# A change to a kernel

A Trainium2 kernel in Tile. Each change is traced through the code before it is run; then its result is given, and at the end why.

## The inputs

From the reference program:

~~~python
D_MODEL = 1024
BATCH = 1
SEQ = 512
DEPTH = 1
GRID_W = 64
CTX_LEN = 256
D_A = D_MODEL
HEAD_A = 64
H_A = D_A // HEAD_A
R_W = 64
R_A = 64
R_G = 128
SHIFT_W = 3
GN_EPS = 64e-5
D_B = D_MODEL
CHUNK = 128
G_B = 8
C_B = D_B // G_B
N_EXP = 16
CAP_FACTOR = 2
D_FF = 2 * D_MODEL
N_RWKV = 3 * D_A + 2 * R_W + 2 * R_A + R_G
N_IN = N_RWKV + 2 * D_B + 2 * D_MODEL
ALPHA = (2 * DEPTH) ** 0.25
BETA = (8 * DEPTH) ** -0.25
LN_EPS = 1e-5
kernel_name = "hybrid_rwkv7_gmlp_ecmoe_diffusion_block"
_first_inputs = setup_inputs
_narrow_inputs = setup_inputs
~~~

The reference program's inputs, by name, type and shape:

~~~text
x: float32 [1, 512, 1024]
c: float32 [1, 1024]
ctx: float32 [1, 256, 1024]
c_ctx: float32 [1024]
ada_w: float32 [1, 1024, 6144]
ada_b: float32 [1, 6144]
w_in: float32 [1, 1024, 7552]
shift_conv: float32 [1, 3, 3456]
w0: float32 [1, 2, 1024]
w2: float32 [1, 2, 64, 1024]
a0: float32 [1, 2, 1024]
a2: float32 [1, 2, 64, 1024]
g2: float32 [1, 128, 1024]
k_k: float32 [1, 1024]
k_a: float32 [1, 1024]
r_k: float32 [1, 16, 64]
lnx_g: float32 [1, 1024]
lnx_b: float32 [1, 1024]
sgu_ln_g: float32 [1, 1024]
sgu_ln_b: float32 [1, 1024]
sgu_w: float32 [1, 8, 128, 128]
sgu_b: float32 [1, 8, 128]
w_branch_a: float32 [1, 1024, 1024]
w_branch_b: float32 [1, 1024, 1024]
w_out: float32 [1, 1024, 1024]
ln1_g: float32 [1, 1024]
ln1_b: float32 [1, 1024]
router_w: float32 [1, 1024, 16]
exp_w1: float32 [1, 16, 1024, 2048]
exp_w3: float32 [1, 16, 1024, 2048]
exp_w2: float32 [1, 16, 2048, 1024]
ln2_g: float32 [1, 1024]
ln2_b: float32 [1, 1024]
~~~

## The kernel

This version passes the check below. Parts that the changes do not touch are left out, as marked.

~~~python
from contextlib import ExitStack
import concourse.bass as bass
import concourse.tile as tile
from concourse import mybir
from concourse._compat import with_exitstack
F32 = mybir.dt.float32
F32R = mybir.dt.float32r
I32 = mybir.dt.int32
AF = mybir.ActivationFunctionType
OP = mybir.AluOpType
AX = mybir.AxisListType
PSUM = bass.MemoryType.PSUM
DRAM = bass.MemoryType.DRAM
D = 1024
KT = 8
TL = 512
TC = 256
TT = TL + TC
C = 64
NCX = TC // C
NCL = TL // C
NC = NCX + NCL
NE = 16
FF = 2048
ALPHA = 2.0 ** 0.25
LN_EPS = 1e-5
GN_EPS = 64e-5
DEC = float(__import__("math").exp(-0.5))
BUFS = {"w": 3, "s": 11, "k4": 33}
PC = {}
_n = 0
for _k, _w in (("w0", 16), ("a0", 16), ("k_k", 8), ("k_a", 8), ("lnx_g", 8), ("lnx_b", 8), ("r_k", 8),
               ("shift", 81), ("ada_b", 16)):
    PC[_k] = _n
    _n += _w
NPC = _n
ROWS = ["sgu_ln_g", "sgu_ln_b", "sgu_b", "ln1_g", "ln1_b", "ln2_g", "ln2_b"]
@with_exitstack
def block_kernel(es: ExitStack, tc, x, ctx, cT, ada_w, ada_b, pc, rows, w_ch, w_vs, w2, a2, g2, sgu_w,
                 wba, wbb, w_out, rw, e1, e3, e2, out):
    nc = tc.nc
    V, S, G, PE, SY = nc.vector, nc.scalar, nc.gpsimd, nc.tensor, nc.sync
    cp = es.enter_context(tc.tile_pool(name="const", bufs=1))
    sm = es.enter_context(tc.tile_pool(name="small", bufs=2))
    big = es.enter_context(tc.tile_pool(name="big", bufs=1))
    pp = es.enter_context(tc.tile_pool(name="ps", bufs=8, space=PSUM))
    dp = es.enter_context(tc.tile_pool(name="dr", bufs=1, space=DRAM))
    es.enter_context(tc.manual_schedule())
    cnt = [0]
    def nm(p):
        cnt[0] += 1
        return f"{p}{cnt[0]}"
    def T(shape, name="t", dt=F32, tag="k4"):
        return big.tile(shape, dt, name=nm(name), tag=tag, bufs=BUFS[tag])
    def P(name="p"):
        return pp.tile([128, 512], F32, name=nm(name), tag="ps")
    def mm(o, l, r, start=True, stop=True):
        PE.matmul(o, l, r, start=start, stop=stop, skip_group_check=True)
    def mm3(o, l, r, start, stop):
        mm(o, l[0], r[0], start, False)
        mm(o, l[0], r[1], False, False)
        mm(o, l[1], r[0], False, stop)
    cTt = cp.tile([128, KT, 2], F32, name="cTt")
    SY.dma_start(cTt, cT)
    pcol = cp.tile([128, NPC], F32, name="pcol")
    SY.dma_start(pcol, pc)
    def col(name, i):
        j = PC[name] + i
        return pcol[:, j:j + 1]
    jp = T([128, 128], "jp", I32)
    G.iota(jp, pattern=[[1, 128]], base=0, channel_multiplier=-1)
    ident = cp.tile([128, 128], F32, name="ident")
    V.tensor_scalar(ident, jp, 0.0, None, op0=OP.is_equal)
    bones = cp.tile([128, 128], F32, name="bones")
    V.memset(bones, 0.0)
    V.memset(bones[0:64, 0:64], 1.0)
    V.memset(bones[64:128, 64:128], 1.0)
    jd = T([128, 64], "jd", I32)
    js = T([128, 64], "js", I32)
# ... lines 80 to 82 left out
    mS = cp.tile([128, 64], F32, name="mS")
    mF = cp.tile([128, 64], F32, name="mF")
    mR = cp.tile([128, 64], F32, name="mR")
    V.tensor_scalar(mS, jd, 0.0, None, op0=OP.is_gt)
    V.tensor_scalar(mF, jd, 0.0, None, op0=OP.is_ge)
    V.tensor_scalar(mR, js, 63.0, None, op0=OP.is_lt)
    rmask = T([128, TT], "rmask")
    G.memset(rmask, 1.0)
    G.memset(rmask[:, ::C], 0.0)
    iotas = cp.tile([128, 64], F32, name="iotas")
    G.iota(iotas, pattern=[[1, 64]], base=0, channel_multiplier=0, allow_small_or_imprecise_dtypes=True)
    omka = cp.tile([128, KT], F32, name="omka")
    V.tensor_scalar(omka, pcol[:, PC["k_a"]:PC["k_a"] + 8], -1.0, 1.0, op0=OP.mult, op1=OP.add)
    gC = cp.tile([128, 2, NC, KT], F32, name="gC")
    def rstd(v, n, eps):
        a = sm.tile([128, n], F32, name=nm("rv"), tag=f"rv{n}")
        y = sm.tile([128, n], F32, name=nm("ry"), tag=f"ry{n}")
        t = sm.tile([128, n], F32, name=nm("rt"), tag=f"rt{n}")
        V.tensor_scalar(a, v, eps, None, op0=OP.add)
        S.activation(t, a, AF.Sqrt)
        V.reciprocal(y, t)
        V.tensor_mul(t, y, y)
        V.tensor_mul(t, t, a)
        V.tensor_scalar(t, t, -0.5, 1.5, op0=OP.mult, op1=OP.add)
        V.tensor_mul(y, y, t)
        return y
    def ln_stats(xt, mv):
        st = sm.tile([128, 2, 6], F32, name=nm("st"), tag="st")
        for h in range(2):
            V.bn_stats(st[:, h, :], xt[:, h * 512:h * 512 + 512])
        V.bn_aggr(mv, st)
    def split(t, shape, eng=None):
        h = T(shape, "H", F32R)
        l = T(shape, "L", F32R)
        S.activation(h, t, AF.Copy)
        (eng or G).tensor_tensor(l, t, h.bitcast(F32), OP.subtract)
        return h, l
    class WStream:
        def __init__(self, srcs, ahead=3, pre=1, eng=None):
            self.srcs, self.ahead, self.pre, self.eng = srcs, ahead, pre, eng
            self.raw, self.hl, self.plain = {}, {}, ()
            self.nl = self.ns = 0
        def load_to(self, n):
            while self.nl < min(n, len(self.srcs)):
                t = T([128, 1024], "w", tag="w")
                SY.dma_start(t, self.srcs[self.nl])
                self.raw[self.nl] = t
                self.nl += 1
        def split_to(self, n):
            while self.ns < min(n, len(self.srcs)):
                self.load_to(self.ns + 1)
                if self.ns not in self.plain:
                    self.hl[self.ns] = split(self.raw.pop(self.ns), [128, 1024], self.eng)
                self.ns += 1
        def get(self, n):
            self.load_to(n + 1 + self.ahead)
            self.split_to(n + 1 + self.pre)
            return self.hl.pop(n)
        def take(self, n):
            self.load_to(n + 1 + self.ahead)
            return self.raw.pop(n)
    sP = cp.tile([128, KT, 32], F32, name="sP")
    V.memset(sP, 0.0)
    S.activation(sP[:, :, 0:2], cTt, AF.Silu)
    md = cp.tile([128, 2, KT, 2], F32, name="md")
    adab_col = pcol[:, PC["ada_b"]:PC["ada_b"] + 16].rearrange("p (a b) -> p a b", a=2)
    xts = []
    mv6 = cp.tile([128, 6, 2], F32, name="mv6")
    for i in range(6):
        xt = T([128, D], "x")
        SY.dma_start(xt, ctx[i * 128:(i + 1) * 128, :] if i < 2 else x[(i - 2) * 128:(i - 1) * 128, :])
        xts.append(xt)
    def ada_load(n, tag="k4"):
        ws = []
        for q in range(4):
            w = T([128, 2, 512], "adaw", tag=tag)
            SY.dma_start(w, ada_w[:, 2 * q:2 * q + 2, n * 512:(n + 1) * 512])
            ws.append(w)
        return ws
    def ada_chunk(ws):
        p = P("ada")
        for k in range(KT):
            g = k % 4
            mm(p[32 * g:32 * g + 32, :], sP[:, k, :], ws[k // 2][:, k % 2, :], start=(k < 4), stop=(k >= 4))
        a = T([128, 512], "adao")
        S.activation(a, p, AF.Copy)
        return a
    aw = [ada_load(n) for n in range(4)]
    for i in range(6):
        ln_stats(xts[i], mv6[:, i, :])
    r6 = rstd(mv6[:, :, 1], 6, LN_EPS)
    for i in range(6):
        V.tensor_scalar(xts[i], xts[i], mv6[:, i, 0:1], r6[:, i:i + 1], op0=OP.subtract, op1=OP.mult)
    for n in range(4):
        a = ada_chunk(aw[n])
        p = P("adt")
        for b in range(4):
            PE.transpose(p[:, b * 128:b * 128 + 128], a[:, b * 128:b * 128 + 128], ident)
        which, b0 = divmod(n * 4, 8)
        dst = md[:, which, b0:b0 + 4, :]
        V.tensor_reduce(dst, p.rearrange("p (b g m) -> p b m g", b=4, g=4)[:, :, 0:2, :], AX.X, OP.add)
        V.tensor_tensor(dst, dst, adab_col[:, which, b0:b0 + 4, None].to_broadcast([128, 4, 2]), OP.add)
        if which == 1:
            V.tensor_scalar(dst, dst, 1.0, None, op0=OP.add)
    zorder = [24, 25, 26]
    for ct in range(KT):
        zorder += [8 + ct, 16 + ct, ct]
    zorder += [27 + g for g in range(8)]
    wsrc = [w_ch[t].rearrange("p k n -> p (k n)") for t in zorder]
    ZV = 27
    wsrc[ZV:ZV] = [w_vs[n, :, 2 * q:2 * q + 2, :].rearrange("p a b -> p (a b)") for n in range(2) for q in range(4)]
    ZU = ZV + 8
    ZG = ZU + 8
    plain = set()
    for j in range(KT):
        wsrc += [t.rearrange("p k n -> p (k n)") for t in (w_ch[43 + j], wbb[j], w_ch[35 + j])]
        for k in range(4 * j, 4 * j + 4):
            plain.add(len(wsrc))
            wsrc.append(ada_w[:, k % 8, 2048 + (k // 8) * 1024:3072 + (k // 8) * 1024])
    zw = WStream(wsrc, ahead=2, pre=1)
    zw.plain = plain
    zw.load_to(3)
    w2p, a2p = [], []
    for d in range(2):
        for lst, src, nme in ((w2p, w2, "w2p"), (a2p, a2, "a2p")):
            t = T([128, D], nme)
            G.memset(t[64 - 64 * d:128 - 64 * d, :], 0.0)
            SY.dma_start(t[64 * d:64 * d + 64, :], src[d])
            lst.append(t)
    zw.split_to(1)
    hL = [[T([128, 2, TL], "hL", F32R, tag="s") for _ in range(4)] for _ in range(2)]
    hC = [[T([128, 4, TC], "hC", F32R) for _ in range(2)] for _ in range(2)]
    def hl(k):
        return hL[0][k // 2][:, k % 2, :], hL[1][k // 2][:, k % 2, :]
    def hc(k):
        return hC[0][k // 4][:, k % 4, :], hC[1][k // 4][:, k % 4, :]
    for k in range(KT):
        for (dst, i0, n, j) in ((hl(k), 2, 4, 0), (hc(k), 0, 2, 1)):
            p = P("ht")
            w = n * 128
            for i in range(n):
                PE.transpose(p[:, i * 128:i * 128 + 128], xts[i0 + i][:, k * 128:k * 128 + 128], ident)
            t = T([128, TL], "hf")
            V.tensor_scalar(t[:, :w], p[:, :w], md[:, 1, k, j:j + 1], md[:, 0, k, j:j + 1], op0=OP.mult, op1=OP.add)
            S.activation(dst[0], t[:, :w], AF.Copy)
            G.tensor_tensor(dst[1], t[:, :w], dst[0].bitcast(F32), OP.subtract)
    def zmm(w, want_ctx):
        wh, wl = (t.rearrange("p (k n) -> p k n", k=KT) for t in w)
        pl = P("zl")
        pc_ = P("zc") if want_ctx else None
        for k in range(KT):
            st, sp = k == 0, k == KT - 1
            hh, hlo = hl(k)
            mm(pl, wh[:, k, :], hh, st, False)
            mm(pl, wh[:, k, :], hlo, False, False)
            if want_ctx:
                ch_, cl = hc(k)
                mm(pc_[:, :TC], wh[:, k, :], ch_, st, False)
                mm(pc_[:, :TC], wh[:, k, :], cl, False, False)
                mm(pc_[:, :TC], wl[:, k, :], ch_, False, sp)
            mm(pl, wl[:, k, :], hh, False, sp)
        return pl, pc_
    def shifted(n, want_ctx, name):
        t = zorder[n]
        pl, pc_ = zmm(zw.get(n), want_ctx)
        o = T([128, TT if want_ctx else TL], name)
        w0c, w1c, w2c = (col("shift", i * 27 + t) for i in range(3))
        for (pz, off, n) in ((pc_, 0, TC), (pl, TC if want_ctx else 0, TL)):
            if pz is None:
                continue
            S.activation(o[:, off:off + n], pz[:, :n], AF.Identity, scale=w1c)
            V.scalar_tensor_tensor(o[:, off + 1:off + n], pz[:, 0:n - 1], w0c, o[:, off + 1:off + n],
                                   op0=OP.mult, op1=OP.add)
            V.scalar_tensor_tensor(o[:, off:off + n - 1], pz[:, 1:n], w2c, o[:, off:off + n - 1],
                                   op0=OP.mult, op1=OP.add)
        return o
    dwt = shifted(0, True, "dw")
    S.activation(dwt, dwt, AF.Tanh)
    dat = shifted(1, True, "da")
    sdg = cp.tile([128, TL], F32, name="sdg")
    dg = shifted(2, False, "dg")
    S.activation(sdg, dg, AF.Sigmoid)
    Ad_ = dp.tile([2, KT, 128, NC, C], F32, name="Ald")
    Rd_ = dp.tile([2, KT, 128, NCL, C], F32, name="Rhd")
    Xd_ = dp.tile([2, KT, 128, NC, 2, C], F32, name="Xkd")
    Vd = [dp.tile([TT, D], F32, name=f"Vd{d}") for d in range(2)]
    Bd = dp.tile([KT, 128, TL], F32, name="Bd")
    spills = []
    def flush():
        for a, b in spills:
            SY.dma_start(a, b)
        spills.clear()
    def ch(ap):
        return ap.rearrange("p (c n) -> p c n", n=C)
    def both(l, r):
        p1, p2 = P("b1"), P("b2")
        mm(p1, l, r[:, TC:TT])
        mm(p2[:, :TC], l, r[:, 0:TC])
        return ((p2[:, :TC], slice(0, TC)), (p1, slice(TC, TT)))
    st_ = {}
    def z_k(ct):
        s = st_[ct] = {}
        s["k"] = shifted(3 + 3 * ct, True, "kt")
        s["sq"] = T([128, TT], "sq")
        S.activation(s["sq"], s["k"], AF.Square, scale=col("k_k", ct))
    def z_v(ct):
        vt = st_[ct]["v"] = shifted(4 + 3 * ct, True, "vt")
        vr = st_[ct]["vr"] = T([128, TT], "vr")
        V.tensor_copy(vr.rearrange("p (a b) -> p a b", b=128), vt.rearrange("p (a b) -> p a b", b=128)[:, :, ::-1])
    def z_r(ct):
        st_[ct]["r"] = shifted(5 + 3 * ct, False, "rt")
    def prep_a(ct):
        s = st_[ct]
        cs = slice(ct * 128, ct * 128 + 128)
        for d in range(2):
            s["a", d] = T([128, TT], "a")
            s["g", d] = T([128, TT], "sg")
            for p, sl_ in both(a2p[d][:, cs], dat):
                S.activation(s["a", d][:, sl_], p, AF.Sigmoid, bias=col("a0", d * 8 + ct))
            for p, sl_ in both(w2p[d][:, cs], dwt):
                S.activation(s["g", d][:, sl_], p, AF.Sigmoid, bias=col("w0", d * 8 + ct))
        rs = s["sq"]
        pr = both(bones, rs)
        for p, sl_ in pr:
            V.tensor_scalar(rs[:, sl_], p, 1e-12, None, op0=OP.max)
        S.activation(rs, rs, AF.Ln)
        S.activation(rs, rs, AF.Exp, scale=-0.5)
        V.scalar_tensor_tensor(rs, s["k"], col("k_k", ct), rs, op0=OP.mult, op1=OP.mult)
        s["kk"] = rs
    def prep_v(ct):
        s = st_[ct]
        cs = slice(ct * 128, ct * 128 + 128)
        for d, src in enumerate((s["v"], s.pop("vr"))):
            vs = T([128, 6, 128], "vs")
            for lo, n in ((0, 4), (4, 2)):
                p = P("vT")
                for i in range(n):
                    t0 = (lo + i) * 128
                    PE.transpose(p[:, i * 128:i * 128 + 128], src[:, t0:t0 + 128], ident)
                S.activation(vs[:, lo:lo + n, :], p[:, :n * 128].rearrange("p (a b) -> p a b", a=n), AF.Copy)
            spills.append((Vd[d][:, cs].rearrange("(a p) n -> p a n", p=128), vs))
    def prep_b(ct, d):
        s = st_[ct]
        kt, rt, kk, a, sg = s["k"], s["r"], s["kk"], s["a", d], s["g", d]
        def rv(ap):
            return ap[:, ::-1] if d else ap
        kd = T([128, TT], "kd")
        V.tensor_scalar(kd, a, col("k_a", ct), omka[:, ct:ct + 1], op0=OP.mult, op1=OP.add)
        V.tensor_mul(kd, kd, kt)
        G.tensor_mul(a, a, kk)
        L = T([128, TT], "L")
        V.tensor_tensor_scan(L, rmask, rv(sg), 0.0, OP.mult, OP.add)
        Ge = T([128, NC, C + 1], "Ge")
        G.memset(Ge[:, :, 0:1], 1.0)
        S.activation(Ge[:, :, 1:], ch(L), AF.Exp, scale=-DEC)
        S.activation(L, L, AF.Exp, scale=DEC)
        V.tensor_copy(gC[:, d, :, ct], Ge[:, :, C])
        if d == 0:
            rk = T([128, TL], "rk")
            V.scalar_tensor_tensor(rk, rt, col("r_k", ct), kd[:, TC:], op0=OP.mult, op1=OP.mult)
            s["rk"] = rk
        ro = T([128, NCL, C], "ro")
        if d == 0:
            G.tensor_mul(ro, Ge[:, NCX:, 1:], ch(rt))
        else:
            G.tensor_mul(ro, Ge[:, 0:NCL, 0:C][:, ::-1, ::-1], ch(rt))
        V.tensor_mul(sg, L, rv(kd))
        V.tensor_mul(L, L, rv(a))
        al = T([128, NC, C], "al")
        V.tensor_mul(al, Ge[:, :, 0:C], ch(rv(kk)) if d == 0 else ch(kk)[:, ::-1, ::-1])
        spills.append((Ad_[d, ct], al))
        spills.append((Rd_[d, ct], ro))
        for e in range(2):
            h = slice(e * 64, e * 64 + 64)
            spills.append((Xd_[d, ct, h, :, e, :], ch(L)[h]))
            spills.append((Xd_[d, ct, h, :, 1 - e, :], ch(sg)[h]))
    def prep_bonus(ct):
        s = st_[ct]
        pb = P("bon")
        mm(pb, bones, s["rk"])
        bo = T([128, TL], "bo")
        V.tensor_mul(bo, pb, s["v"][:, TC:])
        spills.append((Bd[ct], bo))
    vg = []
    def z_vs(n, i):
        if i == 0:
            st_["ws"] = [zw.get(ZV + 4 * n + q) for q in range(4)]
        if n == 0:
            vg.append(T([128, D], "vg"))
        p = P("zv")
        for k in range(KT):
            hh, hlo = (t[:, i * 128:i * 128 + 128] for t in hl(k))
            wh, wl = (t.rearrange("p (a b) -> p a b", a=2)[:, k % 2, :] for t in st_["ws"][k // 2])
            mm3(p, (hh, hlo), (wh, wl), k == 0, k == KT - 1)
        S.activation(vg[i][:, n * 512:n * 512 + 512], p, AF.Gelu)
    for ct in range(KT):
        z_k(ct)
        if ct > 0:
            prep_a(ct - 1)
            prep_v(ct - 1)
        z_v(ct)
        if ct > 0:
            prep_b(ct - 1, 0)
        z_r(ct)
        if ct > 0:
            prep_bonus(ct - 1)
            prep_b(ct - 1, 1)
            st_.pop(ct - 1)
        flush() if ct > 1 else None
    prep_a(KT - 1)
    prep_v(KT - 1)
    for i in range(4):
        z_vs(0, i)
    prep_b(KT - 1, 0)
    prep_bonus(KT - 1)
    prep_b(KT - 1, 1)
    st_.pop(KT - 1)
    zw.eng = V
    for i in range(4):
        z_vs(1, i)
    flush()
    st_.pop("ws")
    steps = [(0, s) for s in range(NCX)] + [(1, s) for s in range(NCL)]
    nst = len(steps)
    def cidx(si, d):
        lat, s = steps[si]
        n = NCL if lat else NCX
        return lat, (n - 1 - s if d else s)
    def uidx(si, d):
        lat, c = cidx(si, d)
        c += NCX if lat else 0
        return NC - 1 - c if d else c
    Asd = dp.tile([nst // 2, 2, 2, 2, 2, KT, 32, 32], F32, name="Asd")
    Xsd = dp.tile([nst // 2, 2, 2, 2, 2, KT, 32, 32], F32, name="Xsd")
    Xpd = dp.tile([nst // 2, 2, 2, 2, KT, 32, 32], F32, name="Xpd")
    tmpi = [cp.tile([128, 256], F32, name=f"tmpi{i}") for i in range(2)]
    AL, XX, AP_, TP, X1, BK, RO, UV, SV = {}, {}, {}, {}, {}, {}, {}, {}, {}
    def halves(e):
        return (slice(0, 64), slice(64, 128)) if e == 0 else (slice(64, 128), slice(0, 64))
    def prep_load(si):
        for d in range(2):
            u = uidx(si, d)
            al = T([128, 2, KT, C], "al")
            xx = T([128, KT, 2, C], "xx")
            for e in range(2):
                own, oth = halves(e)
                G.memset(al[oth, e], 0.0)
                SY.dma_start(al[own, e], Ad_[d, :, own, u, :].rearrange("c p n -> p c n"))
            SY.dma_start(xx.rearrange("p c s n -> p c (s n)"),
                         Xd_[d, :, :, u].rearrange("c p s n -> p c (s n)"))
            AL[si, d], XX[si, d] = al, xx
    def prep(si, d):
# ... lines 435 to 438 left out
        for b in range(2):
# ... lines 440 to 444 left out
            for e in range(2):
                own, oth = halves(e)
                S.activation(ap[own, cc, :], p[own, :, e, :], AF.Copy)
                V.tensor_tensor(al[oth, e, cc, :], p[oth, :, e, :],
                                mS[oth, None, :].to_broadcast([64, 4, C]), OP.mult)
    def wave_out(si):
        w, s = divmod(si, 2)
        av = AP_[si].rearrange("p d c i -> p (d c) i")
        for e in range(2):
            for h in range(2):
                r0 = e * 64 + h * 32
                SY.dma_start(Asd[w, h, s, e].rearrange("d c j i -> j (d c) i"), av[r0:r0 + 32, :, h * 32:h * 32 + 32])
    RS = 6
    inv = {"gen": None}
    def pump(n):
        while n > 0 and inv["gen"] is not None:
            if next(inv["gen"], None) is None:
                inv["gen"] = None
            n -= 1
    def rank1(eng, Dt, X, tm, r0, j, m):
        n = 31 - j
        tv = tm[:, :m * n].rearrange("p (m i) -> p m i", m=m)
        eng.tensor_tensor(tv, Dt[:, j, None, j + 1:].to_broadcast([128, m, n]),
                          X[:, 0:m, j:j + 1].to_broadcast([128, m, n]), OP.mult)
        eng.tensor_tensor(X[:, 0:m, j + 1:], X[:, 0:m, j + 1:], tv, OP.subtract)
    def wave(w):
        Dt = T([128, 32, 32], "Dt")
        SY.dma_start(Dt, Asd[w].rearrange("h s e d c j i -> (h s e d c) j i"))
        X = T([128, 32, 32], "Xt")
        xa, xb = X[:, :RS], X[:, RS:]
        G.memset(X, 0.0)
        G.memset(X.rearrange("p a b -> p (a b)")[:, ::33], 1.0)
        for j in range(RS, 31):
            rank1(G, Dt, xb, tmpi[1], RS, j, j + 1 - RS)
        def gen():
            for j in range(31):
                rank1(V, Dt, xa, tmpi[0], 0, j, min(j + 1, RS))
                yield 1
        inv["gen"] = gen()
        inv["t"] = (w, Dt, X)
    def wave_done():
        pump(99)
        w, Dt, X = inv.pop("t")
        V.tensor_copy(Dt[0:64], X[0:64].rearrange("p m i -> p i m"))
        SY.dma_start(Xsd[w].rearrange("h s e d c m i -> (h s e d c) m i"), X)
        SY.dma_start(Xpd[w].rearrange("s e d c m i -> (s e d c) m i"), Dt[0:64])
    st_tp = {}
    def wave_in(si):
        w, s = divmod(si, 2)
        tp, x1 = st_tp["tp", si % 4], st_tp["x1", si % 2]
        TP[si], X1[si] = tp, x1
        tv = tp.rearrange("p d c i -> p (d c) i")
        for e in range(2):
            for h in range(2):
                r0 = e * 64 + h * 32
                SY.dma_start(tv[r0:r0 + 32, :, h * 32:h * 32 + 32], Xsd[w, h, s, e].rearrange("d c m i -> m (d c) i"))
            SY.dma_start(x1[e * 64:e * 64 + 32, e].rearrange("p d c i -> p (d c) i"),
                         Xpd[w, s, e].rearrange("d c m i -> m (d c) i"))
    def statics():
        for i in range(4):
            st_tp["tp", i] = T([128, 2, KT, C], "tp", tag="s")
            G.memset(st_tp["tp", i], 0.0)
        for i in range(2):
            st_tp["x1", i] = T([128, 2, 2, KT, 32], "x1", tag="s")
            G.memset(st_tp["x1", i], 0.0)
        st_tp["o1"] = T([128, 2, 2, KT, 32], "o1", tag="s")
        G.memset(st_tp["o1"], 0.0)
        for d in range(2):
            st_tp["zn", d] = T([128, 2, KT, C], "zn", tag="s")
            G.memset(st_tp["zn", d], 0.0)
    def row(i, tag="k4"):
        t = T([128, D], "row", tag=tag)
        SY.dma_start(t, rows[i:i + 1, :].to_broadcast([128, D]))
        return t
    sg_g, sg_b, sb_r = row(0), row(1), row(2)
    swt = T([128, 8, 128], "swt")
    SY.dma_start(swt, sgu_w)
    mv4 = cp.tile([128, 4, 2], F32, name="mv4")
    for i in range(4):
        ln_stats(vg[i], mv4[:, i, :])
    r4 = rstd(mv4[:, :, 1], 4, LN_EPS)
    for i in range(4):
        V.tensor_scalar(vg[i], vg[i], mv4[:, i, 0:1], r4[:, i:i + 1], op0=OP.subtract, op1=OP.mult)
        V.tensor_mul(vg[i], vg[i], sg_g)
        V.tensor_add(vg[i], vg[i], sg_b)
    ysH = [T([128, 2, TL], "ysH", F32R) for _ in range(4)]
    ysL = [T([128, 2, TL], "ysL", F32R) for _ in range(4)]
    ug = {}
    def u_z(g):
        pl, _ = zmm(zw.get(ZU + g), False)
        ug[g] = T([128, TL], "u")
        S.activation(ug[g], pl, AF.Gelu)
    def u_s(g):
        p = P("sgu")
        for i in range(4):
            mm(p[:, i * 128:i * 128 + 128], vg[i][:, g * 128:g * 128 + 128], swt[:, g, :])
        t = T([128, 4, 128], "sgt")
        V.tensor_tensor(t, p.rearrange("p (a b) -> p a b", a=4),
                        sb_r[:, None, g * 128:g * 128 + 128].to_broadcast([128, 4, 128]), OP.add)
        u = ug.pop(g)
        V.tensor_mul(u, t.rearrange("p a b -> p (a b)"), u)
        H, L = ysH[g // 2][:, g % 2, :], ysL[g // 2][:, g % 2, :]
        S.activation(H, u, AF.Copy)
        G.tensor_tensor(L, u, H.bitcast(F32), OP.subtract)
    for g in range(9):
        if g < 8:
            u_z(g)
        if g > 0:
            u_s(g - 1)
    Md = dp.tile([KT, 128, TL], F32, name="Md")
    Gd = dp.tile([KT, 128, TL], F32, name="Gd")
    Mo = dp.tile([4, 128, D], F32, name="Mo")
    adb = T([128, D], "adb")
    G.memset(adb, 0.0)
    ones = T([128, 128], "ones")
    G.memset(ones, 1.0)
    late = {}
    def ada_part(k, w):
        wi, k = divmod(k, 8)
        if k == 0:
            SY.dma_start(adb[0:1, :], ada_b[2 * wi:2 * wi + 2, :].rearrange("a n -> (a n)")[None, :])
            late["a"] = T([128, D], "adacc")
        a = late["a"]
        V.scalar_tensor_tensor(a, w, sP[:, k, 0:1], adb if k == 0 else a, op0=OP.mult, op1=OP.add)
    def ada_row(wi):
        a = late.pop("a")
        m = T([128, D], "mod")
        for h in range(2):
            hs = slice(h * 512, h * 512 + 512)
            p = P("adr")
            mm(p, ones, a[:, hs])
            S.activation(m[:, hs], p, AF.Identity, bias=1.0 if wi == 2 else 0.0)
        spills.append((Mo[wi], m))
    prep_load(0)
    prep_load(1)
    for j in range(KT):
        z0 = ZG + 7 * j
        pl, _ = zmm(zw.get(z0), False)
        gs = T([128, TL], "gs")
        S.activation(gs, pl, AF.Sigmoid)
        wh, wl = (t.rearrange("p (k n) -> p k n", k=KT) for t in zw.get(z0 + 1))
        p = P("bb")
        for k in range(KT):
            mm3(p, (wh[:, k, :], wl[:, k, :]), (ysH[k // 2][:, k % 2, :], ysL[k // 2][:, k % 2, :]), k == 0, k == KT - 1)
        V.tensor_mul(gs, gs, p)
        pl, _ = zmm(zw.get(z0 + 2), False)
        ga = T([128, TL], "ga")
        S.activation(ga, pl, AF.Sigmoid)
        flush()
        for k in range(4):
            ada_part(4 * j + k, zw.take(z0 + 3 + k))
        spills.append((Md[j], gs))
        spills.append((Gd[j], ga))
        if j == 1:
            for s in range(2):
                for d in range(2):
                    prep(s, d)
        if j == 2:
            wave_out(0)
            wave_out(1)
            wave(0)
        if j > 3:
            pump(8)
        if j % 2:
            ada_row(j // 2)
    flush()
    statics()
    wave_done()
    wave_in(0)
    wave_in(1)
    def level(si):
        ap, tp, x1, o1 = AP_.pop(si), TP[si], X1.pop(si), st_tp["o1"]
        for d in range(2):
            p = P("l1")
            pv = p[:, :256].rearrange("p (c n) -> p c n", n=32)
            for e in range(2):
                r0 = e * 64 + 32
                for ct in range(KT):
                    mm(pv[r0:r0 + 32, ct], ap[:, d, ct, 32:64], x1[:, e, d, ct, :])
            for e in range(2):
# ... lines 625 to 635 left out
    def vload(dst, si, d):
        lat, c = cidx(si, d)
        t0 = (TC if lat else 0) + (c ^ d) * C
        src = Vd[d][t0:t0 + C, :].rearrange("t (c e n) -> t c e n", c=KT, e=2)
        SY.dma_start(dst[64:128, 0], src[:, :, 0, :])
        SY.dma_start(dst[0:64, 1], src[:, :, 1, :])
    def sv_load(si):
        for d in range(2):
            SV[si, d] = T([128, 2, KT, C], "sv")
            vload(SV[si, d], si, d)
    def uv_load(si):
        for d in range(2):
            lat, c = cidx(si, d)
            UV[si, d] = T([128, 2, KT, C], "uv")
            vload(UV[si, d], si, d)
            if lat:
                ro = RO[si, d] = T([128, 2, KT, C], "ro")
                for e in range(2):
                    own, oth = halves(e)
                    G.memset(ro[oth, e], 0.0)
                    SY.dma_start(ro[own, e], Rd_[d, :, own, c, :].rearrange("c p n -> p c n"))
    def keys_t(si):
        for d in range(2):
            bk = BK[si, d] = T([128, KT, 2, C], "bk")
            xx = XX[si, d]
            for b in range(2):
                p = P("bk")
                for q in range(4):
                    PE.transpose(p[:, q * 128:q * 128 + 128], xx[:, 4 * b + q].rearrange("p s n -> p (s n)"), ident)
                S.activation(bk[:, 4 * b:4 * b + 4], p.rearrange("p (c e n) -> p c e n", c=4, e=2), AF.Copy)
    yt = [None] * 4
    QS = {}
    def zed(si, d):
        al, sv, zn = AL.pop((si, d)), SV[si, d], st_tp["zn", d]
        zp = P("zp").rearrange("p (c n) -> p c n", c=KT)
        for e in range(2):
            for ct in range(KT):
                mm(zp[halves(e)[0], ct], al[:, e, ct, :], sv[:, e, ct, :])
        S.activation(zn[0:64, 0], zp[0:64], AF.Copy, scale=-1.0)
        S.activation(zn[64:128, 1], zp[64:128], AF.Copy, scale=-1.0)
    def you(si, d):
        tp, uv, zn = TP[si][:, d], UV[si, d], st_tp["zn", d]
        up = P("up").rearrange("p (c n) -> p c n", c=KT)
        for e in range(2):
            for ct in range(KT):
                mm(up[halves(e)[0], ct], tp[:, ct, :], zn[:, e, ct, :])
        S.activation(uv[0:64, 0], up[0:64], AF.Copy)
        S.activation(uv[64:128, 1], up[64:128], AF.Copy)
    def state(si, d):
        bk, sv, uv, svn = BK.pop((si, d)), SV[si, d], UV[si, d], SV[si + 1, d]
        u = uidx(si, d)
        sp = P("sp").rearrange("p (c n) -> p c n", c=KT)
        for e in range(2):
            for ct in range(KT):
                mm(sp[halves(e)[0], ct], bk[:, ct, e, :], uv[:, e, ct, :])
        for e in range(2):
            own, _ = halves(e)
            V.tensor_tensor(svn[own, e], sp[own], sv[own, e], OP.add)
            V.tensor_tensor(svn[own, e], svn[own, e], gC[own, d, u, :, None].to_broadcast([64, KT, C]), OP.mult)
    def query(si, d):
        xx, ro = XX.pop((si, d)), RO[si, d]
        qs = QS[si, d] = T([128, 2, KT, C], "qs", tag="w")
        mq = mR if d else mF
        for b in range(2):
            p = P("qs").rearrange("p (c e n) -> p e c n", c=4, e=2)
            for q in range(4):
                ct = 4 * b + q
                mm(p[:, :, q], xx[:, ct].rearrange("p s n -> p (s n)"), ro[:, :, ct, :])
            for e in range(2):
                V.tensor_tensor(qs[:, e, 4 * b:4 * b + 4, :], p[:, e], mq[:, None, :].to_broadcast([128, 4, C]), OP.mult)
    def why(si, d):
        lat, c = cidx(si, d)
# ... lines 708 to 783 left out
    YA, MG = {}, {}
    HALF = ((1, 2), (0, 3))
    def gnorm(i):
        yv = yt[i].rearrange("p (h n) -> p h n", n=64)
        mu = sm.tile([128, 16], F32, name=nm("gm"), tag="gm")
        vr = sm.tile([128, 16], F32, name=nm("gv"), tag="gv")
        V.tensor_reduce(mu, yv, AX.X, OP.add)
        V.tensor_scalar(mu, mu, 1.0 / 64, None, op0=OP.mult)
        V.tensor_tensor(yv, yv, mu[:, :, None].to_broadcast([128, 16, 64]), OP.subtract)
        sq = T([128, 16, 64], "gsq")
        S.activation(sq, yv, AF.Square)
        V.tensor_reduce(vr, sq, AX.X, OP.add)
        V.tensor_scalar(vr, vr, 1.0 / 64, None, op0=OP.mult)
        rg = rstd(vr, 16, GN_EPS)
        V.tensor_tensor(yv, yv, rg[:, :, None].to_broadcast([128, 16, 64]), OP.mult)
    def readout(half):
        H = [T([128, 4, 256], "yAH", F32R) for _ in range(2)]
        L = [T([128, 4, 256], "yAL", F32R) for _ in range(2)]
        YA[half] = (H, L)
        for o, i in enumerate(HALF[half]):
            bo = T([128, KT, 128], "bo")
            SY.dma_start(bo, Bd[:, :, i * 128:i * 128 + 128].rearrange("c p n -> p c n"))
            for b in range(2):
                p = P("yT").rearrange("p (a n) -> p a n", a=4)
                pg = P("gg").rearrange("p (a n) -> p a n", a=4)
                t = T([128, 4, 128], "yf")
                for q in range(4):
                    ct = 4 * b + q
                    PE.transpose(p[:, q, :], yt[i][:, ct * 128:ct * 128 + 128], ident)
                    mm(pg[:, q, :], st_tp["g2"][:, ct * 128:ct * 128 + 128], sdg[:, i * 128:i * 128 + 128])
                for q in range(4):
                    ct = 4 * b + q
                    S.activation(t[:, q, :], p[:, q, :], AF.Identity, scale=col("lnx_g", ct), bias=col("lnx_b", ct))
                V.tensor_add(t, t, bo[:, 4 * b:4 * b + 4, :])
                V.tensor_mul(t, t, pg)
                hd, ld = H[b][:, :, o * 128:o * 128 + 128], L[b][:, :, o * 128:o * 128 + 128]
                S.activation(hd, t, AF.Copy)
                V.tensor_tensor(ld, t, hd.bitcast(F32), OP.subtract)
    def branch_a(half):
        H, L = YA.pop(half)
        gb = []
        for src in (Gd, Md):
            for b in range(2):
                t = T([128, 4, 256], "gb")
                for o, i in enumerate(HALF[half]):
                    SY.dma_start(t[:, :, o * 128:o * 128 + 128],
                                 src[4 * b:4 * b + 4, :, i * 128:i * 128 + 128].rearrange("c p n -> p c n"))
                gb.append(t)
        aws = WStream([wba[j].rearrange("p k n -> p (k n)") for j in range(KT)], ahead=2, pre=1)
        mH = [T([128, 4, 256], "mgH", F32R) for _ in range(2)]
        mL = [T([128, 4, 256], "mgL", F32R) for _ in range(2)]
        MG[half] = (mH, mL)
        for j in range(KT):
            wh, wl = (t.rearrange("p (k n) -> p k n", k=KT) for t in aws.get(j))
            p = P("ba")[:, :256]
            for k in range(KT):
                mm3(p, (wh[:, k, :], wl[:, k, :]), (H[k // 4][:, k % 4, :], L[k // 4][:, k % 4, :]), k == 0, k == KT - 1)
            t = T([128, 256], "mt")
            V.tensor_mul(t, gb[j // 4][:, j % 4, :], p)
            V.tensor_add(t, t, gb[2 + j // 4][:, j % 4, :])
            hd = mH[j // 4][:, j % 4, :]
            S.activation(hd, t, AF.Copy)
            V.tensor_tensor(mL[j // 4][:, j % 4, :], t, hd.bitcast(F32), OP.subtract)
    x1t, h2t = {}, {}
    aff = cp.tile([128, 4, NE], F32, name="aff")
    def norm(t, g, b, eg, eb):
        mv = sm.tile([128, 2], F32, name=nm("mv"), tag="mv")
        ln_stats(t, mv)
        r = rstd(mv[:, 1:2], 1, LN_EPS)
        return mv, r
    def out_proj(half):
        mH, mL = MG.pop(half)
        R = st_tp
        for o, i in enumerate(HALF[half]):
            xr_ = T([128, D], "xr")
            SY.dma_start(xr_, x[i * 128:(i + 1) * 128, :])
            t = T([128, D], "x1")
            for n in range(2):
                ns = slice(n * 512, n * 512 + 512)
                p = P("yx")
                for k in range(KT):
                    l = tuple(m[k // 4][:, k % 4, o * 128:o * 128 + 128] for m in (mH, mL))
                    wh, wl = R["wo"][k]
                    mm3(p, l, (wh[:, ns], wl[:, ns]), k == 0, k == KT - 1)
                V.tensor_mul(t[:, ns], p, R["gt1"][:, ns])
            V.scalar_tensor_tensor(t, xr_, ALPHA, t, op0=OP.mult, op1=OP.add)
            mv, r = norm(t, None, None, None, None)
            V.tensor_scalar(t, t, mv[:, 0:1], r, op0=OP.subtract, op1=OP.mult)
            V.tensor_mul(t, t, R["l1g"])
            V.tensor_add(t, t, R["l1b"])
            x1t[i] = t
            h = T([128, D], "h2")
            mv, r = norm(t, None, None, None, None)
            V.tensor_scalar(h, t, mv[:, 0:1], r, op0=OP.subtract, op1=OP.mult)
            V.tensor_mul(h, h, R["sc2"])
            V.tensor_add(h, h, R["sh2"])
            h2t[i] = h
    def router(i):
# ... lines 882 to 891 left out
        mx = sm.tile([128, 1], F32, name=nm("mx"), tag="mx")
        V.tensor_reduce(mx, p[:, :NE], AX.X, OP.max, negate=True)
        sme = sm.tile([128, 1], F32, name=nm("sme"), tag="sme")
        S.activation(aff[:, i, :], p[:, :NE], AF.Exp, bias=mx, accum_out=sme)
        V.reciprocal(sme, sme)
        V.tensor_scalar(aff[:, i, :], aff[:, i, :], sme, None, op0=OP.mult)
        p = P("aT")
        PE.transpose(p[:NE, :128], aff[:, i, :], ident)
        V.tensor_copy(st_tp["affT"][:, i * 128:i * 128 + 128], p[:NE, :128])
    for si in range(nst):
        run_step(si)
        if si == nst - 3:
            st_tp["g2"] = T([128, D], "g2", tag="s")
            SY.dma_start(st_tp["g2"], g2)
            for i in HALF[0]:
                gnorm(i)
        if si == nst - 2:
            readout(0)
    for i in HALF[1]:
        gnorm(i)
    branch_a(0)
    wos = WStream([w_out[k * 128:(k + 1) * 128, :] for k in range(KT)])
    wos.load_to(3)
    readout(1)
    st_tp["wo"] = [wos.get(k) for k in range(KT)]
    st_tp["gt1"] = T([128, D], "gt1", tag="s")
    SY.dma_start(st_tp["gt1"], Mo[0])
    st_tp["l1g"], st_tp["l1b"] = row(3, "s"), row(4, "s")
    st_tp["sh2"] = T([128, D], "sh2", tag="s")
    SY.dma_start(st_tp["sh2"], Mo[1])
    st_tp["sc2"] = T([128, D], "sc2", tag="s")
    SY.dma_start(st_tp["sc2"], Mo[2])
    st_tp["rw"] = T([128, KT, NE], "rw", tag="s")
    SY.dma_start(st_tp["rw"], rw)
    affT = st_tp["affT"] = T([NE, TL], "affT", tag="s")
    out_proj(0)
    branch_a(1)
    for i in HALF[0]:
# ... lines 930 to 934 left out
    m8 = cp.tile([NE, 8], F32, name="m8")
    V.tensor_copy(wk, affT)
    for _ in range(8):
# ... lines 938 to 941 left out
    V.tensor_scalar(wk, wk, 0.0, None, op0=OP.is_lt)
    slot = T([NE, TL], "slot")
    V.tensor_tensor_scan(slot, on16, wk, 0.0, OP.mult, OP.add)
    V.tensor_mul(slot, slot, wk)
    V.tensor_scalar(slot, slot, -1.0, None, op0=OP.add)
    sl = cp.tile([128, 4, NE], F32, name="sl")
    oh, og = [], []
    for i in range(4):
# ... lines 950 to 953 left out
        V.tensor_tensor(o, iotas[:, None, :].to_broadcast([128, NE, 64]),
                        sl[:, i, :, None].to_broadcast([128, NE, 64]), OP.is_equal)
        oh.append(o)
    for i in range(4):
        o2 = T([128, NE, 64], "og")
        G.tensor_tensor(o2, oh[i], aff[:, i, :, None].to_broadcast([128, NE, 64]), OP.mult)
        og.append(o2)
    xe = {}
    def gather(e0):
        t = T([128, KT, 128], "xe", tag="s")
        for b in range(2):
            p = P("xe")
            for q in range(4):
                k = 4 * b + q
                for i in range(4):
                    mm(p[:, q * 128:q * 128 + 128], h2t[i][:, k * 128:k * 128 + 128],
                       oh[i][:, e0:e0 + 2, :].rearrange("p e s -> p (e s)"), start=(i == 0), stop=(i == 3))
            S.activation(t[:, 4 * b:4 * b + 4, :], p.rearrange("p (a b) -> p a b", a=4), AF.Copy)
        for j in range(2):
            xe[e0 + j] = t[:, :, j * 64:j * 64 + 64]
    acc = [T([128, D], "acc") for _ in range(4)]
    gather(0)
    for e in range(NE):
        if e % 2 == 1 and e + 1 < NE:
            gather(e + 1)
        X = xe[e]
# ... lines 980 to 987 left out
        for hf in range(2):
            pn = [P("hh") for _ in range(2)]
            for k in range(KT):
# ... lines 991 to 994 left out
                for n in range(2):
                    ns = slice(n * 512, n * 512 + 512)
                    mm(pn[n][0:64], X[:, k, :], wa[:, ns], start=(k == 0), stop=(k == KT - 1))
                    mm(pn[n][64:128], X[:, k, :], wb[:, ns], start=(k == 0), stop=(k == KT - 1))
            for n in range(2):
                hd = T([64, 2, 512], "hd", tag="s")
                S.activation(hd[:, 0, :], pn[n][0:64], AF.Silu)
                V.tensor_tensor(hd[:, 1, :], hd[:, 0, :], pn[n][64:128], OP.mult)
                p = P("hT")
                for q in range(4):
# ... lines 1005 to 1007 left out
        py = P("ye")
# ... lines 1009 to 1032 left out
        V.scalar_tensor_tensor(acc[i], x1t[i], ALPHA, acc[i], op0=OP.mult, op1=OP.add)
# ... lines 1034 to 1041 left out
    def pcols(a):
        return np.ascontiguousarray(a).reshape(-1, 128).T
    def blocks(w):
        k, n = w.shape
        return np.ascontiguousarray(w.reshape(k // 128, 128, n // 128, 128).transpose(2, 1, 0, 3))
    w_in = g["w_in"][0]
    nr = 3456
    w_ch = np.concatenate([w_in[:, :nr + 1024], w_in[:, nr + 2048:]], axis=1)
    w_vs = w_in[:, nr + 1024:nr + 2048]
    ada_w = g["ada_w"][0]
    ada_b = g["ada_b"][0]
# ... lines 1053 to 1079 left out
def kernel(**inputs):
# ... lines 1081 to 1085 left out
    for name, a in _layout(inputs).items():
        a = np.ascontiguousarray(a)
        arrays[f"in_{name}"] = a
        args.append(nc.dram_tensor(f"in_{name}", a.shape, mybir.dt.from_np(a.dtype), kind="ExternalInput").ap())
    o = nc.dram_tensor("out_0_dram", (512, 1024), F32, kind="ExternalOutput").ap()
# ... lines 1091 to 1095 left out
~~~

## The check

Each version is built for the chip and then run in the instruction-level simulator with its race detector on. The run must end, and the outputs must be finite and agree with the reference within bounds. A version can fail by a data race, a semaphore race, a deadlock, NaN or inf, wrong values, a read of memory that it has not written, or a refusal by the build. The simulator fills memory that was never written with NaN and refuses most reads of bytes that still belong to an earlier tile. Tile gives a tile its slot at its first write; tiles of one tag take their slots in the order in which the code first writes them, while other ready work may be reordered; a deadlock over slots is found when the kernel is built.

## Change 1, to the kernel above

~~~diff
--- before.py
+++ after.py
@@ -26,7 +26,7 @@
 LN_EPS = 1e-5
 GN_EPS = 64e-5
 DEC = float(__import__("math").exp(-0.5))
-BUFS = {"w": 3, "s": 11, "k4": 33}
+BUFS = {"w": 3, "s": 11, "k4": 35}
 PC = {}
 _n = 0
 for _k, _w in (("w0", 16), ("a0", 16), ("k_k", 8), ("k_a", 8), ("lnx_g", 8), ("lnx_b", 8), ("r_k", 8),
@@ -118,9 +118,9 @@
         (eng or G).tensor_tensor(l, t, h.bitcast(F32), OP.subtract)
         return h, l
     class WStream:
-        def __init__(self, srcs, ahead=3, pre=1, eng=None):
+        def __init__(self, srcs, ahead=3, pre=1, eng=None, plain=None):
             self.srcs, self.ahead, self.pre, self.eng = srcs, ahead, pre, eng
-            self.raw, self.hl, self.plain = {}, {}, ()
+            self.raw, self.hl, self.plain = {}, {}, plain or {}
             self.nl = self.ns = 0
         def load_to(self, n):
             while self.nl < min(n, len(self.srcs)):
@@ -128,19 +128,22 @@
                 SY.dma_start(t, self.srcs[self.nl])
                 self.raw[self.nl] = t
                 self.nl += 1
-        def split_to(self, n):
-            while self.ns < min(n, len(self.srcs)):
-                self.load_to(self.ns + 1)
-                if self.ns not in self.plain:
-                    self.hl[self.ns] = split(self.raw.pop(self.ns), [128, 1024], self.eng)
-                self.ns += 1
+        def step(self):
+            n = self.ns
+            self.load_to(n + 1 + self.ahead)
+            t = self.raw.pop(n)
+            if n in self.plain:
+                self.plain[n](t)
+            else:
+                self.hl[n] = split(t, [128, 1024], self.eng)
+            self.ns += 1
         def get(self, n):
-            self.load_to(n + 1 + self.ahead)
-            self.split_to(n + 1 + self.pre)
+            while self.ns <= n:
+                self.step()
+            want = self.pre
+            while self.ns < len(self.srcs) and len(self.hl) < 1 + want:
+                self.step()
             return self.hl.pop(n)
-        def take(self, n):
-            self.load_to(n + 1 + self.ahead)
-            return self.raw.pop(n)
     sP = cp.tile([128, KT, 32], F32, name="sP")
     V.memset(sP, 0.0)
     S.activation(sP[:, :, 0:2], cTt, AF.Silu)
@@ -193,14 +196,15 @@
     wsrc[ZV:ZV] = [w_vs[n, :, 2 * q:2 * q + 2, :].rearrange("p a b -> p (a b)") for n in range(2) for q in range(4)]
     ZU = ZV + 8
     ZG = ZU + 8
-    plain = set()
+    plain, late = {}, {"row": [], "wi": 0}
     for j in range(KT):
-        wsrc += [t.rearrange("p k n -> p (k n)") for t in (w_ch[43 + j], wbb[j], w_ch[35 + j])]
-        for k in range(4 * j, 4 * j + 4):
-            plain.add(len(wsrc))
-            wsrc.append(ada_w[:, k % 8, 2048 + (k // 8) * 1024:3072 + (k // 8) * 1024])
-    zw = WStream(wsrc, ahead=2, pre=1)
-    zw.plain = plain
+        for q, t in enumerate((w_ch[43 + j], wbb[j], w_ch[35 + j])):
+            wsrc.append(t.rearrange("p k n -> p (k n)"))
+            for k in range(4 * j + (0, 1, 3)[q], 4 * j + (1, 3, 4)[q]):
+                plain[len(wsrc)] = lambda w, k=k: ada_part(k, w)
+                wsrc.append(ada_w[:, k % 8, 2048 + (k // 8) * 1024:3072 + (k // 8) * 1024])
+    ZG1, ZG2, ZGN = 2, 5, 7
+    zw = WStream(wsrc, ahead=2, pre=2, plain=plain)
     zw.load_to(3)
     w2p, a2p = [], []
     for d in range(2):
@@ -209,7 +213,7 @@
             G.memset(t[64 - 64 * d:128 - 64 * d, :], 0.0)
             SY.dma_start(t[64 * d:64 * d + 64, :], src[d])
             lst.append(t)
-    zw.split_to(1)
+    zw.step()
     hL = [[T([128, 2, TL], "hL", F32R, tag="s") for _ in range(4)] for _ in range(2)]
     hC = [[T([128, 4, TC], "hC", F32R) for _ in range(2)] for _ in range(2)]
     def hl(k):
@@ -297,10 +301,15 @@
         for d in range(2):
             s["a", d] = T([128, TT], "a")
             s["g", d] = T([128, TT], "sg")
-            for p, sl_ in both(a2p[d][:, cs], dat):
-                S.activation(s["a", d][:, sl_], p, AF.Sigmoid, bias=col("a0", d * 8 + ct))
-            for p, sl_ in both(w2p[d][:, cs], dwt):
-                S.activation(s["g", d][:, sl_], p, AF.Sigmoid, bias=col("w0", d * 8 + ct))
+        for o, lst, src, bias in (("a", a2p, dat, "a0"), ("g", w2p, dwt, "w0")):
+            for d in range(2):
+                p = P("b1")
+                mm(p, lst[d][:, cs], src[:, TC:])
+                S.activation(s[o, d][:, TC:], p, AF.Sigmoid, bias=col(bias, d * 8 + ct))
+            p = P("b2")
+            for d in range(2):
+                mm(p[:, d * TC:d * TC + TC], lst[d][:, cs], src[:, :TC])
+                S.activation(s[o, d][:, :TC], p[:, d * TC:d * TC + TC], AF.Sigmoid, bias=col(bias, d * 8 + ct))
         rs = s["sq"]
         pr = both(bones, rs)
         for p, sl_ in pr:
@@ -313,7 +322,7 @@
         s = st_[ct]
         cs = slice(ct * 128, ct * 128 + 128)
         for d, src in enumerate((s["v"], s.pop("vr"))):
-            vs = T([128, 6, 128], "vs")
+            vs = T([128, 6, 128], "vs", tag="s")
             for lo, n in ((0, 4), (4, 2)):
                 p = P("vT")
                 for i in range(n):
@@ -377,6 +386,9 @@
         S.activation(vg[i][:, n * 512:n * 512 + 512], p, AF.Gelu)
     for ct in range(KT):
         z_k(ct)
+        if ct > 1:
+            prep_bonus(ct - 2)
+            st_.pop(ct - 2)
         if ct > 0:
             prep_a(ct - 1)
             prep_v(ct - 1)
@@ -385,10 +397,10 @@
             prep_b(ct - 1, 0)
         z_r(ct)
         if ct > 0:
-            prep_bonus(ct - 1)
             prep_b(ct - 1, 1)
-            st_.pop(ct - 1)
         flush() if ct > 1 else None
+    prep_bonus(KT - 2)
+    st_.pop(KT - 2)
     prep_a(KT - 1)
     prep_v(KT - 1)
     for i in range(4):
@@ -397,7 +409,6 @@
     prep_bonus(KT - 1)
     prep_b(KT - 1, 1)
     st_.pop(KT - 1)
-    zw.eng = V
     for i in range(4):
         z_vs(1, i)
     flush()
@@ -516,6 +527,20 @@
         t = T([128, D], "row", tag=tag)
         SY.dma_start(t, rows[i:i + 1, :].to_broadcast([128, D]))
         return t
+    Mo = dp.tile([4, 128, D], F32, name="Mo")
+    adb = T([128, D], "adb")
+    G.memset(adb, 0.0)
+    ones = T([128, 128], "ones")
+    G.memset(ones, 1.0)
+    def ada_part(k, w):
+        wi, k = divmod(k, 8)
+        if k == 0:
+            SY.dma_start(adb[0:1, :], ada_b[2 * wi:2 * wi + 2, :].rearrange("a n -> (a n)")[None, :])
+            late["a"] = T([128, D], "adacc")
+        a = late["a"]
+        V.scalar_tensor_tensor(a, w, sP[:, k, 0:1], adb if k == 0 else a, op0=OP.mult, op1=OP.add)
+        if k == 7:
+            late["row"].append(a)
     sg_g, sg_b, sb_r = row(0), row(1), row(2)
     swt = T([128, 8, 128], "swt")
     SY.dma_start(swt, sgu_w)
@@ -553,21 +578,8 @@
             u_s(g - 1)
     Md = dp.tile([KT, 128, TL], F32, name="Md")
     Gd = dp.tile([KT, 128, TL], F32, name="Gd")
-    Mo = dp.tile([4, 128, D], F32, name="Mo")
-    adb = T([128, D], "adb")
-    G.memset(adb, 0.0)
-    ones = T([128, 128], "ones")
-    G.memset(ones, 1.0)
-    late = {}
-    def ada_part(k, w):
-        wi, k = divmod(k, 8)
-        if k == 0:
-            SY.dma_start(adb[0:1, :], ada_b[2 * wi:2 * wi + 2, :].rearrange("a n -> (a n)")[None, :])
-            late["a"] = T([128, D], "adacc")
-        a = late["a"]
-        V.scalar_tensor_tensor(a, w, sP[:, k, 0:1], adb if k == 0 else a, op0=OP.mult, op1=OP.add)
     def ada_row(wi):
-        a = late.pop("a")
+        a = late["row"].pop(0)
         m = T([128, D], "mod")
         for h in range(2):
             hs = slice(h * 512, h * 512 + 512)
@@ -578,21 +590,20 @@
     prep_load(0)
     prep_load(1)
     for j in range(KT):
-        z0 = ZG + 7 * j
+        z0 = ZG + ZGN * j
+        zw.eng = V
         pl, _ = zmm(zw.get(z0), False)
         gs = T([128, TL], "gs")
         S.activation(gs, pl, AF.Sigmoid)
-        wh, wl = (t.rearrange("p (k n) -> p k n", k=KT) for t in zw.get(z0 + 1))
+        wh, wl = (t.rearrange("p (k n) -> p k n", k=KT) for t in zw.get(z0 + ZG1))
         p = P("bb")
         for k in range(KT):
             mm3(p, (wh[:, k, :], wl[:, k, :]), (ysH[k // 2][:, k % 2, :], ysL[k // 2][:, k % 2, :]), k == 0, k == KT - 1)
         V.tensor_mul(gs, gs, p)
-        pl, _ = zmm(zw.get(z0 + 2), False)
+        pl, _ = zmm(zw.get(z0 + ZG2), False)
         ga = T([128, TL], "ga")
         S.activation(ga, pl, AF.Sigmoid)
         flush()
-        for k in range(4):
-            ada_part(4 * j + k, zw.take(z0 + 3 + k))
         spills.append((Md[j], gs))
         spills.append((Gd[j], ga))
         if j == 1:
@@ -605,8 +616,9 @@
             wave(0)
         if j > 3:
             pump(8)
-        if j % 2:
-            ada_row(j // 2)
+        if late["row"]:
+            ada_row(late["wi"])
+            late["wi"] += 1
     flush()
     statics()
     wave_done()
@@ -911,7 +923,7 @@
         gnorm(i)
     branch_a(0)
     wos = WStream([w_out[k * 128:(k + 1) * 128, :] for k in range(KT)])
-    wos.load_to(3)
+    wos.step()
     readout(1)
     st_tp["wo"] = [wos.get(k) for k in range(KT)]
     st_tp["gt1"] = T([128, D], "gt1", tag="s")
~~~

### Trace

**1. Hunks in order.**
- `BUFS["k4"]` goes 33 → 35.
- `WStream`: `plain` becomes a dict of callbacks. `step`/`get` replace `split_to`/`take`.
- `wsrc`: the four ada slices of each j are interleaved at positions 1, 3, 4, 6 of 7. `pre=2`, offsets 2, 5, 7.
- `zw.step()` replaces `zw.split_to(1)`.
- `prep_a`: the two context halves share one PSUM tile "b2".
- `vs` moves from tag "k4" to tag "s".
- `prep_bonus` and `st_.pop` run one iteration later.
- `zw.eng = V` moves into the j loop.
- `Mo`, `adb`, `ones` and `ada_part` move ahead of the SGU. Finished rows queue in `late["row"]`.
- `wos.step()` replaces `wos.load_to(3)`.

**2. Space.** The largest visible tiles of w, s and k4 are 1024 fp32, 4096 B. Slots are 3+11+35 = 49, so 200704 B.
Visible const tiles: cTt 64, pcol 169 columns 676, ident and bones 1024, three masks 768, iotas 256, omka 32, gC 768, sP 1024, md 128, mv6 48, sdg 2048, tmpi 2048, mv4 32, aff 256, m8 32, sl 256. The sum is 9460, about 9504 with padding to 32 B.
Small tiles: rv/ry/rt for n = 6, 4, 16, 1 come to 480, st 64, gm and gv 128, mv, mx and sme 96. That is 768, doubled 1536.
The total is 211744 B. The Trainium skill's SBUF page gives about 208 KiB usable per partition, 212992 B. About 1.2 KiB is left. Omitted lines could hold a further const tile; on the printed lines it fits.

**3. Indices of the stream.** For one j: weight at 0, ada 4j at 1, weight at 2, ada 4j+1 and 4j+2 at 3 and 4, weight at 5, ada 4j+3 at 6. This agrees with `ZG1, ZG2, ZGN = 2, 5, 7`. `lambda w, k=k` binds k at creation.

**4. Is `ada_part` defined before a callback runs?** After `get(ZU+5)`, `hl` holds ZU+6 and ZU+7. `get(ZU+6)` splits ZG. `get(ZU+7)` starts with {ZU+7, ZG}, runs ZG+1 as a callback and then splits ZG+2. That is the first callback, inside the SGU loop; `def ada_part`, `adb` and its memset stand before it. The z_vs calls stop well short of ZG.

**5. Do all 32 parts and four rows happen?** At j=1, `get(ZG+12)` needs three entries and steps past ZG+13, which is k=7; `late["row"]` gains row 0 and `ada_row(0)` runs in that iteration. k=15 is at ZG+27, passed at j=3; k=23 at j=5. At j=7, `get(ZG+54)` holds one entry and steps to the end, ZG+55, k=31. `late["wi"]` therefore runs 0 to 3, and the `flush()` after the loop stores the last `Mo`. The next accumulator replaces `late["a"]` only after the old tile has been appended to the list. The overwrite of `adb[0:1, :]` follows a read by the earlier k=0 operation, which Tile tracks.

**6. w slots.** `step` at n loads through n+2 with `ahead=2`. Tile n+2 takes the slot of n−1, whose split or callback was emitted in the preceding step. Three slots suffice. For `wos`, `ahead=3` loads four tiles at the first step; the fourth needs slot 0, whose reader is the split right after it. Of these four DMAs that split waits on the first only, so no cycle closes between them.

**7. Tag s: can `vs` starve?** hL holds 8 of 11 slots, leaving 3. Iteration 1 writes two vs tiles, and `flush() if ct > 1` skips. Iteration 2 writes two more before its flush, so the fourth needs the first one's slot, whose DMA stands later in the code.
That DMA depends only on its own vs tile and on no vs write. Ready work may be reordered, so it can go out ahead. The k4 tag of the passing version gives evidence. At `prep_b(1,1)` it held 11 lasting tiles, 11 unflushed ones of ct 0, about 18 of ct 1 and 5 of ct 2, far over 33, so it already needed early spill DMAs. No cycle closes for vs. hL finishes its first writes before any vs, and `statics` follows the last zmm.

**8. k4 with the longer lookahead.** Count tiles that cannot be freed by a ready DMA. At `prep_b(ct-1,0)`: w2p/a2p 4, hC 4, dwt, dat, rmask 3, two ahead pairs 4, k, sq, v, r, two a, two sg 8, rk 1, five temporaries, and k, sq, v, vr of ct 4. The sum is 33, under 35. At `prep_b(ct-1,1)` it is 32. At `z_vs(0)` the lora and hC tiles are dead: rmask 1, ws 8, hl 4, ct 7's 8, vg 4, giving 25.
In the j loop: ys 8, adb and ones 2, al and xx 8, Dt and X 2, AP 2 (allocation not printed), three pairs 6, adacc up to 2, gs and ga 2, mod 1: 33. It fits, though narrowly.

**9. PSUM sharing in `prep_a`.** `mm(p[:, d*TC:...])` is followed by a ScalarE read, then a second start matmul goes into the other half. The skill's PSUM page says `first_mm` clears bits and not data, and each half is one complete matmul. Could TensorE write d=1 while ScalarE reads d=0 in that bank? Tile's bank tracker serializes two engines on one bank within a tensor, so the read of d=0 and the write of d=1 are ordered. Both halves of each `a` and `sg` are written before prep_b: `TC:` by b1, `:TC` by b2.

**10. Delayed bonus.** At ct=2, `prep_bonus(0)` reads `rk` and `v`, both still in `st_[0]`. `prep_bonus(KT-2)` after the loop takes ct 6, then ct 7 has its own call. Every `Bd[ct]` is spilled and flushed before the readout.

**11. Engines.** The u splits now run on GpSimd from SBUF to SBUF, which is legal, and the callbacks read SBUF on VectorE. `run_step`, `level` and `prep` are partly unseen, so the verdict rests on printed lines.

**12. Forecast.** No certain fault was found. The riskiest new access is the matmul into the second half of "b2" beside the ScalarE read, closed by the same-bank serialization of that tile. What remains is the thin SBUF margin, then a slot deadlock on k4 or s. The version is expected to pass.

Verdict before the run: it passes the check (chance of passing: 75 in 100).

### Result

The version deadlocked.

~~~text
DeadlockException: Deadlock detected!
Tile w228_1237 (needed by I-1238, InstDMACopy from kernel.py::128) is waiting for a slot of tag 'w' of pool 'big' (bufs=3); all of that tag's slots are held by w178_975, w188_1027, w215_1153.
Tile vs212_1142 (needed by I-1148, InstActivation from kernel.py::331) is waiting for a slot of tag 's' of pool 'big' (bufs=11); all of that tag's slots are held by hL57_288, hL58_289, hL59_290, hL60_291, hL61_292, hL62_293, hL63_294, hL64_295, vs159_869, vs162_880, vs209_1131.
If the tiles on a line above must be live at the same time, raise bufs= for their tag or give some of them another tag.
  line 1103, in kernel: with tile.TileContext(nc) as tc:
~~~

## Trying a fix

The message names two waits. I-1148, the ScalarE write of vs212 in `prep_v(1)`, needs an "s" slot; eight hL tiles, vs159, vs162 and vs209 hold all 11. I-1238, the load of w228 in `z_r(2)`, needs a "w" slot; w178 is split only in `z_v(2)`, on ScalarE behind I-1148. The stores freeing vs159 and vs162 stand behind I-1238 on SyncE, because `flush() if ct > 1` skips iteration 1. So the cycle closes, contrary to step 7. Moving `vs` to "s" left three slots for four tiles, and `pre=2` made SyncE need a split emitted after `prep_v(1)`. A repair must put ct 0's stores ahead of iteration 2's loads. Flushing in iteration 1 does that, keeping tag and lookahead; the other iterations already flush.

~~~diff
--- before.py
+++ after.py
@@ -399,5 +399,5 @@
         if ct > 0:
             prep_b(ct - 1, 1)
-        flush() if ct > 1 else None
+        flush()
     prep_bonus(KT - 2)
     st_.pop(KT - 2)
~~~

Before vs212, SyncE now holds the stores of vs159 and vs162, which depend only on iteration 1, so the wait for a slot ends. With every iteration flushed, k4 peaks at about 33 of 35 before `prep_b` of d=1, whose earlier spills can then leave. The j loop also counts about 33, with two AP tiles likely in left-out lines. Those lines and the thin SBUF margin remain the risks; a pass is expected. Chance of passing: 80 in 100.

The patched version passed the check.

The run confirms that the deadlock is gone; nothing ran on a chip. The patch cures the fault for the check and keeps every part of the change, but iteration 2's loads now queue behind ct 0's stores. That is more than a repair must do: the stores need only stand ahead of the load in `z_r(2)`, so a `flush()` before `prep_v(ct - 1)` would break this cycle too, untested. Nor did `pre=2` make that load need a split emitted after `prep_v(1)`: `step` counts `ahead` from the tile that it splits, where the old `get` counted from the tile asked for, so with `pre=1` the load would still wait for the split issued in `z_v(2)`. "the other iterations already flush" is false for ct=0, which also skipped, with nothing to store. The two AP tiles are a guess.

## Why change 1 failed

The deciding rule is that each queue keeps the written order: the code asks for `tc.manual_schedule()`, and the message fits that, since the spill of vs159 had its data. Before the change, the load in `z_r(2)` took a slot whose split `z_k(2)` had already issued ahead of `prep_v(1)`. SY could therefore run on to the conditional flush while ScalarE waited for a tile.

On a chip. The build stops while the instructions are being ordered, so no program exists and nothing reaches a chip.

The trace in hindsight. Step 7 found the shortage ("the fourth needs the first one's slot, whose DMA stands later in the code") and then closed it with "Ready work may be reordered, so it can go out ahead". The printed `tc.manual_schedule()` was never weighed, and the DMAs already written ahead on SY were not listed.

Its evidence does not bear that out. k4 exceeding 33 before the flush does not show that DMAs jump their queue: SY can run ahead of the compute engines in its own order.

Step 6 said "Three slots suffice" without asking what stands before that split on ScalarE. Step 8 counted only tiles "that cannot be freed by a ready DMA", the same assumption. Step 12 named a slot deadlock only as a residue. Step 5 placed two callbacks one call late: `get(ZG+9)` already steps past k=7 and `get(ZG+51)` past k=31, in the same iterations, so its conclusion stands.

The patched version left the slot counts, the lookahead and the place of `vs` as they were, and passed once the flush was unconditional.

To carry over. When a change moves spilled tiles to a tag with few free slots, or deepens a load lookahead under `manual_schedule`, follow each slot's releasing instruction back through everything written before it on its own queue. A release whose data is ready still waits behind a blocked load there.
